# A change to a kernel

A Trainium2 kernel in Tile. Each change is traced through the code before it is run; then its result is given, and at the end why.

## The inputs

From the reference program:

~~~python
D_MODEL = 1024
BATCH = 1
SEQ = 512
DEPTH = 1
HEAD_DIM = 64
NSA_HEADS = 8
NSA_KV_GROUPS = 2
NSA_REP = NSA_HEADS // NSA_KV_GROUPS
SB_HEADS = 8
CMP_BLOCK = 32
CMP_STRIDE = 16
CMP_HIDDEN = 2 * HEAD_DIM
SEL_BLOCK = 64
SEL_TOPK = 8
WINDOW = 512
Q_BLOCK = 128
SEL_Q_CHUNK = 64
D_FF = -(-8 * D_MODEL // (3 * 256)) * 256
RMS_EPS = 1e-6
NEG_INF = -1e30
FORCE_PRIORITY = 1e4
ATTN_SCALE = 1.0 / math.sqrt(HEAD_DIM)
NSA_Q_DIM = NSA_HEADS * HEAD_DIM
NSA_KV_DIM = 6 * NSA_KV_GROUPS * HEAD_DIM
NSA_GATE_DIM = 3 * NSA_HEADS
SB_QKV_DIM = 3 * SB_HEADS * HEAD_DIM
MERGE_DIM = 2 * D_MODEL
D_IN = NSA_Q_DIM + NSA_KV_DIM + NSA_GATE_DIM + SB_QKV_DIM + MERGE_DIM
IN_SPLITS = (NSA_Q_DIM, NSA_Q_DIM + NSA_KV_DIM, NSA_Q_DIM + NSA_KV_DIM + NSA_GATE_DIM,
             NSA_Q_DIM + NSA_KV_DIM + NSA_GATE_DIM + SB_QKV_DIM)
kernel_name = "hybrid_nsa_stickbreaking_gated_block"
_drawn_inputs = setup_inputs
def setup_inputs(seed: int = 0) -> dict:
    key = jax.random.key(seed)
    ks = jax.random.split(key, 20)
    def dense(k, shape, fan_in):
        return jax.random.normal(k, shape, jnp.float32) * (fan_in ** -0.5)
    def gain(k, shape):
        return 1.0 + 0.05 * jax.random.normal(k, shape, jnp.float32)
    L = DEPTH
    cmp_in = CMP_BLOCK * HEAD_DIM
    return {
        "x": jax.random.normal(ks[0], (BATCH, SEQ, D_MODEL), jnp.float32),
        "c": jax.random.normal(ks[1], (BATCH, D_MODEL), jnp.float32),
        "w_ada": dense(ks[2], (L, D_MODEL, 6 * D_MODEL), D_MODEL),
        "b_ada": 0.02 * jax.random.normal(ks[3], (L, 6 * D_MODEL), jnp.float32),
        "norm_mix_g": gain(ks[4], (L, D_MODEL)),
        "w_in": dense(ks[5], (L, D_MODEL, D_IN), D_MODEL),
        "cmp_pos_k": 0.02 * jax.random.normal(ks[6], (L, CMP_BLOCK, HEAD_DIM), jnp.float32),
        "cmp_w1_k": dense(ks[7], (L, cmp_in, CMP_HIDDEN), cmp_in),
        "cmp_w2_k": dense(ks[8], (L, CMP_HIDDEN, HEAD_DIM), CMP_HIDDEN),
        "cmp_pos_v": 0.02 * jax.random.normal(ks[9], (L, CMP_BLOCK, HEAD_DIM), jnp.float32),
        "cmp_w1_v": dense(ks[10], (L, cmp_in, CMP_HIDDEN), cmp_in),
        "cmp_w2_v": dense(ks[11], (L, CMP_HIDDEN, HEAD_DIM), CMP_HIDDEN),
        "w_proj_a": dense(ks[12], (L, NSA_Q_DIM, D_MODEL), NSA_Q_DIM),
        "w_proj_b": dense(ks[13], (L, SB_HEADS * HEAD_DIM, D_MODEL), SB_HEADS * HEAD_DIM),
        "w_out": dense(ks[14], (L, D_MODEL, D_MODEL), D_MODEL),
        "norm_ffn_g": gain(ks[15], (L, D_MODEL)),
        "w_ffn_gate": dense(ks[16], (L, D_MODEL, D_FF), D_MODEL),
        "w_ffn_up": dense(ks[17], (L, D_MODEL, D_FF), D_MODEL),
        "w_ffn_down": dense(ks[18], (L, D_FF, D_MODEL), D_FF),
        "norm_final_g": gain(ks[19], (D_MODEL,)),
    }
def setup_inputs(seed=0):
    import zlib
    import numpy as np
    out = dict(_drawn_inputs(seed))
    spreads = {}
    factors = {'cmp_pos_k': 174.793, 'cmp_pos_v': 28.519}
    for name, (base, spread) in spreads.items():
        noise = np.random.default_rng([zlib.crc32(name.encode()), seed]).standard_normal(out[name].shape)
        drawn = base * np.exp(spread * noise) if base else spread * noise
        out[name] = __import__('jax').numpy.asarray(drawn.astype(out[name].dtype))
    for name, factor in factors.items():
        out[name] = (out[name] * factor).astype(out[name].dtype)
    return out
~~~

## The kernel

This version passes the check below. Parts that the changes do not touch are left out, as marked.

~~~python
from contextlib import ExitStack
import concourse.bass as bass
from concourse import mybir
from concourse.masks import make_identity
F32 = mybir.dt.float32
R = mybir.dt.float32r
AF = mybir.ActivationFunctionType
OP = mybir.AluOpType
S = 512
D = 1024
KT = 8
NT = 4
# ... lines 13 to 18 left out
PLAN = {'SLACK': 30.0,
 'BAG': {'sh': 12,
         'ba': 20,
         'bd': 20,
         'dup': 4,
# ... lines 24 to 45 left out
         'ws': 1},
 'ENG': {'sh': 'PE',
# ... lines 48 to 50 left out
         'ld': 'SP',
# ... lines 52 to 56 left out
         'ws': 'DVE',
# ... lines 58 to 75 left out
         'dup': 'POOL',
# ... lines 77 to 113 left out
 'NC': 3,
# ... lines 115 to 117 left out
class Pace:
# ... lines 119 to 128 left out
    def lat(self, eng, frm):
        return self.LAT.get(eng, {}).get(frm, 60.0)
# ... lines 131 to 154 left out
    def clocked(self, at, work, cols):
        rate = cols / work
        while work > 1e-6:
            tick = int(at // self.TICK)
            speed = 1.0 if self.cols.get(tick - 1, 0.0) >= 3072.0 else 0.5
            part = min(work, max(1.0, (tick + 1) * self.TICK - at) * speed)
            self.cols[tick] = self.cols.get(tick, 0.0) + part * rate
# ... lines 162 to 164 left out
    def note(self, eng, op, args, kw):
        aps = [v for v in list(args) + list(kw.values()) if hasattr(v, "free_size")]
        out, ins = aps[0], aps[1:]
        at = self.t[eng]
        for v in ins:
            e, f = self.ready.get(v.tensor.name, (None, 0.0))
            at = max(at, f + self.lat(eng, e))
        for v in aps:
            if v.space == bass.MemoryType.PSUM:
                e, f = self.seen.get(v.tensor.name, (eng, 0.0))
# ... lines 175 to 218 left out
class Node:
    def __init__(self, engs, fn, deps, alloc, free, keys):
        self.engs, self.fn, self.deps, self.alloc, self.free, self.keys = engs, fn, deps, alloc, free, keys
        self.eng = self.end = None
class Sched:
    SLACK = PLAN['SLACK']
    BAG = PLAN["BAG"]
    ENG = PLAN["ENG"]
    def __init__(self, pace, caps):
        self.pace, self.caps = pace, caps
        self.slots = {k: [] for k in caps}
        self.streams = {k: [] for k in self.ENG}
        self.keys = {}
    def node(self, stream, fn, deps=(), alloc=(), free=(), keys=()):
        e = self.ENG[stream]
        n = Node(e if isinstance(e, tuple) else (e,), fn, [d for d in deps if d is not None], list(alloc), list(free), list(keys))
        self.streams[stream].append(n)
        return n
# ... lines 237 to 240 left out
    def key(self, k):
        self.keys[k] = max(self.pace.t.values())
    def open_at(self, tag):
        live = self.slots[tag]
        n = len(live) - self.caps[tag]
        at, frm = (0.0, None) if n < 0 else sorted(((h.get("end", 1e30), h.get("eng")) for h in live), key=lambda q: q[0])[n]
        return (at, frm) if at < 1e30 else None
    def start_of(self, n, eng):
# ... lines 249 to 254 left out
        for k in n.keys:
            if k not in self.keys:
                return None
            est = max(est, self.keys[k])
# ... lines 259 to 265 left out
    def run(self, until=None):
        while until is None or any(n.end is None for n in until):
            best = {}
            for pr, k in enumerate(self.ENG):
                for n in self.streams[k][:self.BAG.get(k, 1)]:
# ... lines 271 to 276 left out
            est, _, k, n, n.eng = min(best.values(), key=lambda b: b[:2])
# ... lines 278 to 287 left out
def block_kernel(tc, x, c, w_ada, b_ada, norm_mix_g, w_in, cmp_pos_k, cmp_w1_k, cmp_w2_k,
# ... lines 289 to 301 left out
    wg_v, wu_v, wd_v, wo_v = kview(w_gate), kview(w_up), kview(w_down), kview(w_out)
# ... lines 303 to 305 left out
    strm = es.enter_context(tc.tile_pool(name="strm", bufs=2))
# ... lines 307 to 321 left out
    def load_raw(k, n, srcs):
        raw = strm.tile([128, 1024], F32, name="raw", tag="raw", bufs=4)
        v = raw[:, 0:k * n].rearrange("p (k n) -> p k n", n=n)
# ... lines 325 to 341 left out
    def proj(ps, hl, hhi, hlo, ks=range(KT), off=0, t0=0, t1=S):
        ks = list(ks)
# ... lines 344 to 360 left out
    def ada_acc(dst, raw, k0, n):
        for k in range(n):
            kk = k0 + k
            if kk == 0:
                nc.vector.tensor_scalar(dst, raw[:, k], csil[:, 0:1], None, op0=OP.mult)
            else:
                nc.vector.scalar_tensor_tensor(dst, raw[:, k], csil[:, kk:kk + 1], dst, op0=OP.mult, op1=OP.add)
# ... lines 368 to 414 left out
    def bank(tag, bufs=2):
# ... lines 416 to 429 left out
    CH = PLAN['CH']
    def stage_load(q, keys):
        for key, ap, n in (("gmix", norm_mix_g[0], 8), ("bada", b_ada[0], 48), ("gffn", norm_ffn_g[0], 8),
                           ("posk", cmp_pos_k[0].rearrange("j d -> (j d)"), 16),
                           ("posv", cmp_pos_v[0].rearrange("j d -> (j d)"), 16)):
            if key in keys:
# ... lines 436 to 465 left out
    if PLAN["WARM"][0]:
# ... lines 467 to 470 left out
    caps = {"raw": 4, "hl": 3, "q2": 10, "k4": 5, "s": 2, "tp": 2, "acc": 2, "mm": 2, "kp": 2, "sg": 2, "A": 8, "ph": 2,
            "pl": 2, "half": 1, "Rb": 2, "tc": 1, "X": 1, "XH": 1, "vbm": 1, "ada": 1, "cs": 1, "s1": 1, "ar": 8, "cg": 1, "br": 1, "sgt": 2, "S": 2, "M": 1, "pt": 2, "junkf": 1, "o": 2, "wv": 3}
    sd = Sched(pace, caps)
    node = sd.node
    hws = sd.hold("q2") if PLAN["WARM"][0] else None
    ready_n, hold_of = {}, {}
    def load_node(k, n, srcs):
        cell, h = {}, {}
        def ld():
            cell["raw"] = load_raw(k, n, srcs)
        return node("ld", ld, alloc=[("raw", h)]), cell, h
# ... lines 482 to 484 left out
    SPARE = {"vn": (8, []), "k4": (4, ["k4"] * 2), "q2": (2, ["q2"] * 4), "yp": (2, ["s1", "br", "ada"])}
    def conv_spare(srcs, where):
        cell, ld, lc, hraw = {}, *load_node(KT, 128, srcs)
        nk, tags = SPARE[where]
        hs = [(tag, {}) for tag in tags]
        def tiles():
# ... lines 491 to 496 left out
            return [Y["yp"].tile([128, S], R, name="hly", tag=t, bufs=1) for t in ("s0", "s1", "br")] + [
                att.tile([128, S], R, name="hly", tag="adaacc")]
        def hi():
            cell["two"] = [t.rearrange("p (k j n) -> p k j n", k=nk, j=2) for t in tiles()]
            for q, t in enumerate(cell["two"]):
                nc.scalar.activation(t[:, :, 0], lc["raw"][:, q * nk:(q + 1) * nk], AF.Copy)
        def lo():
            for q, t in enumerate(cell["two"]):
                nc.vector.tensor_tensor(t[:, :, 1], lc["raw"][:, q * nk:(q + 1) * nk], t[:, :, 0].bitcast(F32), op=OP.subtract)
        a = node("ca", hi, [ld], alloc=hs, keys=["y"])
        return node("cd", lo, [a], free=[hraw]), cell, {}
    def conv_nodes(k, n, srcs, pre=None):
        cell, hl = {}, {}
        ld, lc, hraw = pre or load_node(k, n, srcs)
        def hi():
            cell["hl"] = strm.tile([128, k, 2, n], R, name="hl", tag="hl", bufs=3)
            nc.scalar.activation(cell["hl"][:, :, 0], lc["raw"], AF.Copy)
        def lo():
            nc.vector.tensor_tensor(cell["hl"][:, :, 1], lc["raw"], cell["hl"][:, :, 0].bitcast(F32), op=OP.subtract)
        return split_nodes(ld, hi, lo, [("hl", hl)], [hraw]), cell, hl
# ... lines 517 to 541 left out
    def k_evac(hs, dst, nm):
        def f(last, cell, hmm):
# ... lines 544 to 551 left out
            for half, dep in ((0, a), (1, b)):
                for j, h in enumerate(hs):
                    def dup(j=j, half=half):
                        t = cell["r"][j].bitcast(F32)
                        nc.gpsimd.dma_start(t[64:128, half], t[0:64, half])
                    ready_n[f"{nm}{h}"], hold_of[f"{nm}{h}"] = node("dup", dup, [dep]), hk4[j]
# ... lines 558 to 600 left out
    def wsmall(name, tag, shape=(64, 128), dt=F32):
        return wk.tile(list(shape), dt, name=name, tag=tag, bufs=1)
    def quad_sum(deps, ps_of, n, htp, then):
# ... lines 604 to 613 left out
        a = node("ba", cp, deps, alloc=[("cs", hcs)])
        return node("bd", add, [a], free=[htp]), cell, hcs
    def compress(which):
# ... lines 617 to 620 left out
        def evac(last, fc, hmm):
# ... lines 622 to 631 left out
            a = node("ea", xa, [last], alloc=[("X", hX)], keys=["wk"])
# ... lines 633 to 655 left out
        def stage2():
# ... lines 657 to 729 left out
            n = node("dup", lambda: nc.gpsimd.dma_start(t[64:128], t[0:64]), [n])
            ready_n["c", which] = n
        return stage1, stage2
    def add_ada(chunk, nh, dst, row, acc_tag, keys=(), rec=None):
        rec = [] if rec is None else rec
        cell, hacc, htp = {"n": None}, {}, {}
        cs = slice(chunk * D + nh * 512, chunk * D + nh * 512 + 512)
        def brow_ld():
            cell["br"] = Y["yp"].tile([128, S], F32, name="brow", tag="br", bufs=1)
            nc.sync.dma_start(cell["br"][0:1], b_ada[0:1, cs])
# ... lines 740 to 755 left out
        def quarter(q):
            if q == 2 and row:
                cell["hb"] = {}
                cell["nb"] = node("ld", brow_ld, alloc=[("br", cell["hb"])], keys=keys)
            ld, lc, hraw = load_node(2, 512, [(0, 2, 0, 512, wada_v[:, q * 2:q * 2 + 2, cs])])
            for k in range(2):
                def acc(k=k):
                    if q == 0 and k == 0:
                        cell["acc"] = att.tile([128, S], F32, name="adaacc", tag="adaacc") if acc_tag == "ada" else qf("adaacc")
                    ada_acc(cell["acc"], lc["raw"][:, k:k + 1], q * 2 + k, 1)
                cell["n"] = node("bd", acc, [cell["n"], ld], alloc=[(acc_tag, hacc)] if q == 0 and k == 0 else [],
                                 free=[hraw] if k else [], keys=keys)
# ... lines 768 to 798 left out
    def fin_nodes(acc_of, last, hacc, write, deps=()):
# ... lines 800 to 804 left out
        return node("fo", lambda: write(acc_of(), cell["hf"]), [a] + list(deps), free=[hacc, hh])
    rb_n = [0]
    def sb_nodes(hd):
        As, hA, mul, cell, hacc = {}, {}, {}, {}, {}
        def stage(i):
# ... lines 810 to 833 left out
            b = node("ex", kp_, [a], alloc=[("kp", hkp)], keys=["wk"])
# ... lines 835 to 837 left out
        for i in PLAN["SBI"]:
# ... lines 839 to 862 left out
    def cmp_nodes(i):
        isl = slice(i * 128, (i + 1) * 128)
        cell, hs, htc, htp, hch = {}, {}, {}, {}, {}
        def s_():
            cs = cell["cs"] = bank("s").rearrange("p (a b n) -> p a b n", b=2, n=32)
            for g in range(2):
                for r in range(4):
                    nc.tensor.matmul(cs[:, r * 2 + g], qa[g * 4 + r][:, isl], kc[:, :, g * 32:g * 32 + 32], start=True, stop=True)
        def st_():
            t = cell["t"] = wk.tile([128, 8, 32], F32, name="tc", tag="tc", bufs=1)
            nc.vector.tensor_tensor(t, cell["cs"][:, :, 1], Dc[:, i:i + 1].to_broadcast([128, 8, 32]), op=OP.add)
            nc.vector.tensor_tensor(t, t, cell["cs"][:, :, 0], op=OP.add)
# ... lines 875 to 909 left out
    def nsa_nodes(i, g, cm):
# ... lines 911 to 914 left out
        for br in range(2):
            Es, hA, c2n, exs, c2s = {}, {}, {}, [], []
            for r in range(4):
# ... lines 918 to 926 left out
                def st_(r=r, br=br, hh=hh):
                    T = cell["T", br, r] = wtile("sg", "T")
# ... lines 929 to 935 left out
                nb = PLAN["CB"][br]
                def c1_(r=r, br=br, ci=ci, nb=nb):
                    cs = slice(ci - 3 * (nb - 1), ci + 1, 3)
# ... lines 939 to 941 left out
                    nc.vector.reciprocal(cg, sums[:, i, cs])
                    nc.vector.tensor_tensor(cg, cg, gat[:, i, cs], op=OP.mult)
# ... lines 944 to 958 left out
            for j in range(i + 1):
# ... lines 960 to 973 left out
                t = node("T", t_, list(c2n.values()), alloc=[("tp", htp)], free=list(hA.values()) if j == i else [])
# ... lines 975 to 987 left out
    Y = {}
# ... lines 989 to 993 left out
    def add_y(m):
        cs = slice(m * 128, m * 128 + 128)
        cell = {}
        cv, pc, hl = conv_nodes(8, 128, [(0, 4, 0, 128, wpa_v[:, :, cs]), (4, 8, 0, 128, wpb_v[:, :, cs])])
        last, hs, hacc, h1 = None, {}, {}, {}
        for k in range(8):
# ... lines 1000 to 1003 left out
            last = node("mm", mm, [last or cv], alloc=[(("s", hs), ("acc", hacc))[k // 4]] if k % 4 == 0 else [],
                        free=[hl] if k == 7 else [], keys=["y"])
        def sig():
            cell["s0"] = Y["yp"].tile([128, S], F32, name="s0", tag="s0", bufs=1)
            nc.scalar.activation(cell["s0"], m0s[0][:, m], AF.Sigmoid)
            cell["s1"] = Y["yp"].tile([128, S], F32, name="s1", tag="s1", bufs=1)
            nc.scalar.activation(cell["s1"], y_p1[m][1]["ps"], AF.Sigmoid)
        def mix():
            s0, s1 = cell["s0"], cell["s1"]
            nc.vector.tensor_tensor(s0, s0, cell["ps", 0], op=OP.mult)
            nc.vector.tensor_tensor(s1, s1, cell["ps", 1], op=OP.mult)
            nc.vector.tensor_tensor(s0, s0, s1, op=OP.add)
            split_act(Y["y"][m][:, 0], Y["y"][m][:, 1], s0)
        n_ymm["last"] = last
        a = node("ea", sig, [y_p1[m][0]], alloc=[("s1", h1)], free=[y_p1[m][2]] + (h_m0 if len(n_y) == KT - 1 else []), keys=["y"])
# ... lines 1019 to 1022 left out
    def x_load(t):
        return node("ld", lambda: nc.sync.dma_start(xt[t], x[t * 128:(t + 1) * 128]))
# ... lines 1025 to 1040 left out
    def vec_nodes(ld, tile, rows_n, c0):
# ... lines 1042 to 1046 left out
        n = node("sh", tr, [ld], alloc=[("tp", htp)])
        return node("c1", lambda: nc.vector.tensor_copy(vec[:, c0:c0 + rows_n], cell["tp"][:, 0:rows_n]), [n], free=[htp])
    def rms_nodes(lds):
        for t, ld in enumerate(lds):
# ... lines 1051 to 1053 left out
            sqs.append(node("ph", sq, [ld], alloc=[("k4", hj)], free=[hj]))
# ... lines 1055 to 1081 left out
    XP = PLAN['XP']
    n_m, n_a, n_hh, n_hl, n_wv = {}, {}, {}, {}, {}
    ada_raw, wv_raw = {}, {}
    def ada_load(ci, q):
        k0, n = CH[ci][:2]
        nk, w, cell, har = 4 // n, n * 128, {}, {}
        def ld():
# ... lines 1089 to 1093 left out
        ada_raw[ci, q] = node("ld", ld, alloc=[("ar", har)]), cell, har
    def wv_load(k):
        cell, hwv = {}, {}
        def ld():
            cell["r"] = sp.tile([128, 512], F32, name="wv", tag="wv", bufs=3)
            nc.sync.dma_start(cell["r"], wi_v[:, k, VB:VB + 512])
        wv_raw[k] = node("ld", ld, alloc=[("wv", hwv)]), cell, hwv
    def ada1_nodes(ci, n_cs, n_vec):
# ... lines 1102 to 1104 left out
        last, late, lds = [None] * par, [], []
        by_dve = [kk for kk in range(KT) if kk not in by_pe]
        nk = 4 // n
        for q in range(KT // nk):
# ... lines 1109 to 1112 left out
            if len(dv) < nk:
                late.append(har)
# ... lines 1115 to 1126 left out
        def cols():
            cell["ps"] = bank("tp")
            for i in range(2):
                for j in range(n):
                    cs = slice(j * 128, (j + 1) * 128)
                    parts = [(ada_raw[ci, kk // nk][1]["r"][:, kk % nk, i, cs], csil[:, kk:kk + 1]) for kk in by_pe]
                    parts += [(cell["acc"][:, b, i, cs], ones[:, 0:1]) for b in range(par)]
# ... lines 1134 to 1141 left out
        m = node("sh", cols, lds + [n_cs] + last, alloc=[("tp", htp)], free=([hacc] if by_dve else []) + late)
# ... lines 1143 to 1180 left out
    for tok in PLAN["LD"]:
# ... lines 1182 to 1190 left out
    for ci in PLAN["BS"]:
        ada1_nodes(ci, n_cs, n_vec)
    cqk = {}
    for tok in PLAN["CA"]:
# ... lines 1195 to 1199 left out
    if PLAN["WARM"][0]:
        wcell, hw = {}, {}
        n = xl[PLAN["WARM"][1]]
        def warm_mm(j):
            if j == 0:
                wcell["ps"] = bank("acc")
            nc.tensor.matmul(wcell["ps"], warm_t[:, 0:128], warm_t, start=(j == 0), stop=(j == PLAN["WARM"][0] - 1))
        for j in range(PLAN["WARM"][0]):
# ... lines 1208 to 1214 left out
    for k, ws in PLAN["MM"]:
        for w in ws:
# ... lines 1217 to 1226 left out
            wdep = {"q": cq[0], "k": ck[0]}.get(w, n_wv[k][0])
            free = ([{"q": cq[2], "k": ck[2]}[w]] if k == KT - 1 else []) if w in ("q", "k") else ([n_wv[k][1]] if w == 3 else [])
            n_pm[w] = node("mm", mm, [n_pm.get(w), wdep, n_hh[k], n_hl[k]], alloc=[(PTAG[w], hps[w])] if k == 0 else [], free=free)
# ... lines 1230 to 1283 left out
    for tok in PLAN["MID"]:
# ... lines 1285 to 1304 left out
    for i in PLAN["NI"]:
# ... lines 1306 to 1309 left out
    def xr_load(half):
# ... lines 1311 to 1314 left out
        n_xr[half] = node("ld", f, keys=["y"])
# ... lines 1316 to 1327 left out
    y_tokens(PLAN["YL"])
# ... lines 1329 to 1359 left out
    def square(t, half, dep, junk_of, alloc=()):
# ... lines 1361 to 1366 left out
    def wrow_vn(view, gidx, half):
        cell = {}
        ld, lc, hraw = load_node(2, 512, [(0, 2, 0, 512, view[:, gidx * 2:gidx * 2 + 2, half * 512:(half + 1) * 512])])
        def hi():
            cell["hl"] = att.tile([128, NT, 4, 2, 64], R, name="hlw", tag="vn").rearrange("p a b c d -> p (a b c d)").rearrange("p (k j n) -> p k j n", k=2, j=2)
            nc.scalar.activation(cell["hl"][:, :, 0], lc["raw"], AF.Copy)
        def lo():
            nc.vector.tensor_tensor(cell["hl"][:, :, 1], lc["raw"], cell["hl"][:, :, 0].bitcast(F32), op=OP.subtract)
        a = node("ca", hi, [ld], keys=["y"])
# ... lines 1376 to 1378 left out
    def token_nodes(view, ngr, half, tags, lhs, dep_of, kp, toks=range(NT), vg=None, then=None):
        cvs = []
        for g in range(ngr):
            cvs.append((wrow_vn if g == vg else wrow)(view, g, half))
            if then is not None and g >= PLAN["G2"]:
# ... lines 1384 to 1387 left out
        for g, t in order:
# ... lines 1389 to 1398 left out
            last[t] = node("mm", mm, [last.get(t), cvs[g][0]] + dep_of(g), alloc=[(tg[t], hps_[t])] if g == 0 else [],
# ... lines 1400 to 1404 left out
    node("rt", lambda: preload(AF.Sqrt), list(n_sig.values()))
# ... lines 1406 to 1457 left out
    def spare_convs():
        for q, where in enumerate(PLAN["FC"][1:]):
            v, p = (wg_v, wu_v)[q % 2], q // 2
            c0 = [(0, KT, 0, 128, v[:, :, p * 128:(p + 1) * 128])]
            spare.append(conv_spare(c0, where) if where != "hl" else conv_nodes(KT, 128, c0))
    for half, toks, tags, kp, wl in PLAN["WP"]:
        if wl == PLAN["FC"][0]:
            spare_convs()
        if wl is not None:
            y_tokens(PLAN["WL"][wl])
        ps, hps_, last = token_nodes(wo_v, 4, half, tags, lambda k: (Y["y"][k][:, 0], Y["y"][k][:, 1]),
                                     lambda g: [n_y[2 * g], n_y[2 * g + 1]], kp, toks, PLAN["VG"] if wl == 1 else None)
        if wl == 1 and PLAN["FC"][0] == 2:
# ... lines 1471 to 1475 left out
    w_done = list(n_h2.values())
    Fp = {}
    mm_last = {}
    n_ah, n_h, ah, al, h, T, n_T, slots = {}, {}, {}, {}, {}, {}, {}, {}
    TAGS = [("acc", "s"), ("acc", "s"), ("mm", "mm"), ("tp", "tp")]
    units = [0]
    def ffn_unit(p, cvs, t0, t1, last_piece):
# ... lines 1483 to 1489 left out
            for k in range(KT):
                def mm(i=i, k=k, wc=wc):
                    if k == 0:
                        cell[i] = bank(tags[i])[:, 0:w]
                    wt = wc["hl"] if "hl" in wc else wc["two"][k * len(wc["two"]) // KT]
                    kk = k if "hl" in wc else k % (KT // len(wc["two"]))
                    mm3(cell[i], wt, h2["hi"][:, k, t0:t1], h2["lo"][:, k, t0:t1], kk, kk, k == 0, k == KT - 1)
                mm_last["n"] = last[i] = node("mm", mm, [last[i] or cv] + ([n_h2[t, k // 4] for t in toks] if p < 2 else []),
                               alloc=[(tags[i], hb[i])] if k == 0 else [], free=[hl] if last_piece and k == KT - 1 else [])
        hsg = {}
        def silu():
            cell["sg"] = Fp["p"].tile([128, S], F32, name="sgt", tag="sgt")[:, t0:t1]
            nc.scalar.activation(cell["sg"], cell[0], AF.Silu)
        def mul():
            nc.vector.tensor_tensor(h_of(p)[:, t0:t1], cell["sg"], cell[1], op=OP.mult)
        a = node("ea", silu, [last[0]], alloc=[("sgt", hsg)], free=[hb[0]], keys=["fp"])
        n_h[p] = n_h.get(p, []) + [node("ed", mul, [a, last[1]], free=[hb[1], hsg])]
        return a
    def h_of(p):
        if p not in h:
            h[p] = Fp["p"].tile([128, S], F32, name="hf", tag=f"h{p}", bufs=1)
        return h[p]
    N11, N12, N21, N22 = ((slice(0, 4), slice(0, 256)), (slice(0, 4), slice(256, 512)),
                          (slice(4, 8), slice(0, 256)), (slice(4, 8), slice(256, 512)))
    def h2f(part, q):
        return h2[part][:, q[0], q[1]].bitcast(F32)
    def token_sums():
        def accum(cell, steps):
            def f():
                s = cell["s"].rearrange("p (k n) -> p k n", k=4)
                for o, i0, i1, op in steps(s):
                    if op is None:
                        nc.vector.scalar_tensor_tensor(o, i0, -1.0, i1, op0=OP.mult, op1=OP.subtract)
                    else:
                        nc.vector.tensor_tensor(o, i0, i1, op=op)
            return f
        def split(nm, cell, dep, free):
            def hi():
                T[nm] = Fp["p"].tile([128, 2, 4, 256], R, name=f"T{nm}", tag=f"T{nm}", bufs=1)
                nc.scalar.activation(T[nm][:, 0], cell["s"].rearrange("p (k n) -> p k n", k=4), AF.Copy)
            def lo():
                nc.vector.tensor_tensor(T[nm][:, 1], cell["s"].rearrange("p (k n) -> p k n", k=4),
                                        T[nm][:, 0].bitcast(F32), op=OP.subtract)
            a = node("th", hi, [dep], keys=["fp"])
            n_T[nm] = node("tl", lo, [a], free=free)
        def diff(cell, a, b):
            def steps(s):
                return [(s, h2f("hi", a), h2f("hi", b), OP.subtract), (s, s, h2f("lo", a), OP.add),
                        (s, s, h2f("lo", b), OP.subtract)]
            def f():
                cell["s"] = Fp["p"].tile([128, 1024], F32, name="ws", tag="S", bufs=2)
                accum(cell, steps)()
            return f
        def nsub(cell, frm, b):
            def steps(s):
                return [(s, frm["s"].rearrange("p (k n) -> p k n", k=4), h2f("hi", b), None), (s, s, h2f("lo", b), OP.subtract)]
            def f():
                if "s" not in cell:
                    cell["s"] = Fp["p"].tile([128, 1024], F32, name="ws", tag="S", bufs=2)
                accum(cell, steps)()
            return f
        c1_, c2_, c3_, h1_, h2_, h3_ = {}, {}, {}, {}, {}, {}
        w = list(n_h2.values())
        a = node("ts", diff(c1_, N11, N12), w, alloc=[("S", h1_)], keys=["fp"])
        split(1, c1_, a, [])
        b = node("ts", nsub(c2_, c1_, N22), [a], alloc=[("S", h2_)], keys=["fp"])
        split(2, c2_, b, [])
        c = node("ts", nsub(c1_, c2_, N21), [b, n_T[1]], keys=["fp"])
        n_T[2].free.append(h2_)
        split(4, c1_, c, [h1_])
        d = node("ts", diff(c3_, N22, N12), w, alloc=[("S", h3_)], keys=["fp"])
        split(3, c3_, d, [h3_])
    def conv_halves(ld, lc, hraw):
        cell, hl = {}, {}
        def hi(k0):
            if k0 == 0:
                cell["hl"] = strm.tile([128, KT, 2, 128], R, name="hl", tag="hl", bufs=3)
            nc.scalar.activation(cell["hl"][:, k0:k0 + 4, 0], lc["raw"][:, k0:k0 + 4], AF.Copy)
        def lo():
            nc.vector.tensor_tensor(cell["hl"][:, :, 1], lc["raw"], cell["hl"][:, :, 0].bitcast(F32), op=OP.subtract)
        n = node("ca", lambda: hi(0), [ld], alloc=[("hl", hl)])
        n = node("ca", lambda: hi(4), [n])
        return node("cd", lo, [n], free=[hraw]), cell, hl
    late = []
    def strassen_unit(p):
        cell, hx, hy, hpt, hsg = {}, {}, {}, {}, {}
        tags = TAGS[units[0] % 4]
        units[0] += 1
        cs = slice(p * 128, (p + 1) * 128)
# ... lines 1579 to 1598 stand in the diff
        wm, hm = {}, {}
        def mhi():
            wm["hl"] = Fp["p"].tile([128, 4, 2, 128], R, name="hlm", tag="M", bufs=1)
            nc.scalar.activation(wm["hl"][:, :, 0], ru["raw"][:, 4:8], AF.Copy)
        def mlo():
            nc.vector.tensor_tensor(wm["hl"][:, :, 1], ru["raw"][:, 4:8], wm["hl"][:, :, 0].bitcast(F32), op=OP.subtract)
        cm = split_nodes(ldu, mhi, mlo, [("M", hm)], [hu])
        last = [None]
        def product(wt, k0, mov, dep, bank_of, first, end, free=(), alloc=()):
            for k in range(4):
                def mm(k=k):
                    if k == 0 and alloc:
                        cell[alloc[0][2]] = bank(alloc[0][0])
                    if mov in T:
                        mh, ml = T[mov][:, 0, k], T[mov][:, 1, k]
                    else:
                        mh, ml = (h2[s_][:, mov[0].start + k, mov[1]] for s_ in ("hi", "lo"))
                    o = bank_of()
                    hl = wt["hl"]
                    nc.tensor.matmul(o, hl[:, k0 + k, 0], mh, start=first and k == 0, stop=False, skip_group_check=True)
                    nc.tensor.matmul(o, hl[:, k0 + k, 0], ml, start=False, stop=False, skip_group_check=True)
                    nc.tensor.matmul(o, hl[:, k0 + k, 1], mh, start=False, stop=k == 3, skip_group_check=True)
                last[0] = node("mm", mm, [last[0]] + dep + ([n_T[mov]] if isinstance(mov, int) else []),
                               alloc=[a[:2] for a in alloc] if k == 0 else [], free=list(free) if k == 3 else [])
            return last[0]
        def X():
            return cell["X"][:, 0:256]
        def Y0():
            return cell["Y"][:, 256:512]
        def Y1():
            return cell["Y"][:, 0:256]
        def pt(i):
            if "pt" not in cell:
                cell["pt"] = Fp["p"].tile([128, 4, 256], F32, name="pt", tag="pt", bufs=2)
            return cell["pt"][:, i]
        def copy(i, src):
            return lambda: nc.scalar.activation(pt(i), src(), AF.Copy)
        def sg(i):
            if "sg" not in cell:
                cell["sg"] = Fp["p"].tile([128, S], F32, name="sgt", tag="sgt")
            return cell["sg"][:, i * 256:(i + 1) * 256]
        p2 = product(wg, 4, N21, [cg], Y0, True, True, [], alloc=[(tags[1], hy, "Y")])
        r2 = node("rd", lambda: nc.scalar.activation(sg(0), Y0(), AF.Copy), [p2], alloc=[("sgt", hsg)], keys=["fp"])
        if late:
            late.pop()()
        p1 = product(wg, 0, N11, [cg], X, True, False, [hlg], alloc=[(tags[0], hx, "X")])
        r1 = node("rd", copy(0, X), [p1], alloc=[("pt", hpt)])
        p5 = product(wa, 0, 1, [ca, r2], Y1, True, False)
        r5 = node("rd", copy(2, Y1), [p5])
        p6 = product(wb, 0, 2, [cb, r1], X, False, False)
        r6 = node("rd", copy(1, X), [p6])
        p3 = product(wb, 4, N22, [r5], Y1, False, True, [hlb])
        p7 = product(wa, 4, 3, [r6], X, False, False, [hla])
        r7 = node("rd", copy(3, X), [p7])
        end_ = {}
        def tail():
            p4 = product(wm, 0, 4, [cm, r7], X, False, True, [hm])
            n_h[p] = [node("ed", m0, [g0, p4], free=[hx]), node("ed", m1, [g1, b], free=[hpt, hsg])]
            end_["p4"] = p4
        def silu(i):
            return lambda: nc.scalar.activation(sg(i), sg(i), AF.Silu)
        def m0():
            nc.vector.scalar_tensor_tensor(h_of(p)[:, 0:256], X(), -1.0, sg(0), op0=OP.mult, op1=OP.mult)
        def m1():
            nc.vector.scalar_tensor_tensor(h_of(p)[:, 256:512], pt(3), -1.0, sg(1), op0=OP.mult, op1=OP.mult)
        a = node("ed", lambda: nc.vector.tensor_tensor(sg(0), pt(0), sg(0), op=OP.add), [r1, r2])
        g0 = node("ea", silu(0), [a])
        a = node("ed", lambda: nc.vector.tensor_tensor(sg(1), pt(1), Y1(), op=OP.add), [r6, p3], free=[hy])
        g1 = node("ea", silu(1), [a])
        b = node("ed", lambda: nc.vector.tensor_tensor(pt(3), pt(3), pt(2), op=OP.add), [r7, r5])
        late.append(tail)
        if p == FT - 1:
            late.pop()()
        return p5, p6, p3, end_, r7
    SLOTS = [("T1", i, 4) for i in range(4)] + [("T2", i, 4) for i in range(4)]
    SLOTS += [(g, i, 8) for g in ("h_hi", "h_lo") for i in range(8)] + [("T4", i, 4) for i in range(4)]
    SLOTS += [(f"h{p}", None, 1) for p in range(FT)]
    def slot(i):
        tag, j, n = SLOTS[i]
        if tag not in slots:
            pl = hp if tag[:2] == "h_" else Fp["p"]
            slots[tag] = pl.tile([128, S] if j is None else [128, n, S], R, name=f"hs_{tag}", tag=tag, bufs=1)
        return slots[tag] if j is None else slots[tag][:, j]
    def split_h(p):
# ... lines 1683 to 1688 left out
        a = node("zh", hi, n_h[p] + [ends_[min(p // 2, 3)], n_ah.get(p - 3)] + ([ends_[4]] if p > 1 else []))
# ... lines 1690 to 1692 left out
    def row_pair():
        if "g2b" not in Fp:
            t = Fp["p"].tile([128, 2 * D], F32, name="g2b", tag="T3", bufs=1)
            Fp["g2b"], Fp["gfb"] = t[:, 0:D], t[:, D:2 * D]
    def ada2_nodes():
        for nh in range(2):
            cs = slice(5 * D + nh * 512, 5 * D + nh * 512 + 512)
            cell, hacc, htp, hbr = {}, {}, {}, {}
            last = None
            def brow(cs=cs, cell=cell):
                cell["br"] = Fp["p"].tile([128, S], F32, name="brow2", tag="o", bufs=2)
                nc.sync.dma_start(cell["br"][0:1], b_ada[0:1, cs])
            nb = node("ld", brow, alloc=[("o", hbr)], keys=["fp"])
            for q in range(4):
                ld, lc, hraw = load_node(2, 512, [(0, 2, 0, 512, wada_v[:, q * 2:q * 2 + 2, cs])])
                for k in range(2):
                    def acc(q=q, k=k, lc=lc, cell=cell):
                        if q == 0 and k == 0:
                            cell["acc"] = Fp["p"].tile([128, S], F32, name="acc2", tag="o", bufs=2)
                        ada_acc(cell["acc"], lc["raw"][:, k:k + 1], q * 2 + k, 1)
                    last = node("bd", acc, [last, ld], alloc=[("o", hacc)] if q == 0 and k == 0 else [],
                                free=[hraw] if k else [], keys=["fp"])
# ... lines 1715 to 1720 left out
            def post(nh=nh, cell=cell):
                row_pair()
                nc.scalar.activation(Fp["g2b"][:, nh * 512:(nh + 1) * 512], cell["ps"], AF.Copy)
# ... lines 1724 to 1729 left out
    first = [(p, *(spare[2 * p:2 * p + 2] or (ffn_conv(p, wg_v), ffn_conv(p, wu_v)))) for p in range(PLAN["NP"])]
    for t0, t1 in PLAN["PIECES"]:
# ... lines 1732 to 1735 left out
    for p in range(PLAN["NP"], PLAN["NC"]):
        a_last = ffn_unit(p, (ffn_conv(p, wg_v), ffn_conv(p, wu_v)), 0, S, True)
    token_sums()
    for p in range(PLAN["NC"], FT):
# ... lines 1740 to 1745 left out
    def gf_load():
        row_pair()
        nc.gpsimd.dma_start(Fp["gfb"], norm_final_g[None, :].to_broadcast([128, D]))
    n_gf = node("dup", gf_load, [mm_last["n"]], keys=["fp"])
    n_fsq, f_ss, f_pre = {}, {}, {}
    n_x2 = {}
    def down_post(half, t, ps, hps_, last):
# ... lines 1753 to 1755 left out
        def mul():
            cell["tmp"] = Fp["p"].tile([128, S], F32, name="dtmp", tag="sgt")
            nc.vector.tensor_tensor(cell["tmp"], ps[t], Fp["g2b"][:, hs], op=OP.mult)
# ... lines 1759 to 1762 left out
        n_fsq[half, t], f_ss[half, t] = square(t, half, n, lambda: Fp["p"].tile([128, S], F32, name="junkf", tag="junkf", bufs=1), "junkf")
        if half == 0:
            f_pre[t] = rms_pre(f_ss[0, t], n_fsq[0, t])
            n_x2[t] = node("bd", lambda: nc.vector.tensor_tensor(x1[0][:, t], x1[0][:, t], Fp["gfb"][:, 0:512], op=OP.mult), [n_fsq[0, t], n_gf])
            return
        n_ri, rc = rms_post(f_pre[t], f_ss[1, t], n_fsq[1, t])
        for hh in range(2):
            ho, oc = {}, {}
            def fo(hh=hh, oc=oc):
                oc["o"] = Fp["p"].tile([128, S], F32, name="o", tag="o", bufs=2)
                if hh == 0:
                    nc.scalar.activation(oc["o"], x1[0][:, t], AF.Copy, scale=rc["ri"])
                else:
                    nc.vector.scalar_tensor_tensor(oc["o"], x1[1][:, t], rc["ri"], Fp["gfb"][:, 512:1024], op0=OP.mult, op1=OP.mult)
# ... lines 1777 to 1780 left out
    for half, tags in enumerate((PLAN["DT0"], PLAN["DT1"])):
        ps, hps_, last = token_nodes(wd_v, FT // 2, half, tags, lambda k: (ah[k], al[k]),
                                     lambda g: [n_ah[2 * g], n_ah[2 * g + 1]], PLAN["KP"][2 + half], then=g2 if half == 0 else None)
# ... lines 1784 to 1800 left out
    yp = ys.enter_context(tc.tile_pool(name="yp", bufs=2, reuse_waits="tile"))
    y = [yp.tile([128, 2, S], R, name=f"y{m}", tag=f"y{m}", bufs=1) for m in range(KT - 1)]
    g1b = yp.tile([128, D], F32, name="g1b", tag="g1b", bufs=1)
    for tag in ("q2", "k4"):
        for h in sd.slots[tag]:
            h.setdefault("end", max(pace.t.values()))
# ... lines 1807 to 1828 left out
    fp = es.enter_context(tc.tile_pool(name="fp", bufs=2, reuse_waits="tile"))
    Fp["p"] = fp
    sd.keys["fp"] = pace.t["ACT"]
# ... lines 1832 to 1857 left out
~~~

## The check

Each version is built for the chip and then run in the instruction-level simulator with its race detector on. The run must end, and the outputs must be finite and agree with the reference within bounds. A version can fail by a data race, a semaphore race, a deadlock, NaN or inf, wrong values, a read of memory that it has not written, or a refusal by the build. The simulator fills memory that was never written with NaN and refuses most reads of bytes that still belong to an earlier tile. Tile gives a tile its slot at its first write; tiles of one tag take their slots in the order in which the code first writes them, while other ready work may be reordered; a deadlock over slots is found when the kernel is built.

## Change 1, to the kernel above

~~~diff
--- before.py
+++ after.py
@@ -1579,20 +1579,24 @@
         ldg, rg, hg = load_node(KT, 128, [(0, KT, 0, 128, wg_v[:, :, cs])])
         ldu, ru, hu = load_node(KT, 128, [(0, KT, 0, 128, wu_v[:, :, cs])])
         sa, sb, hsa, hsb = {}, {}, {}, {}
+        def s13():
+            sa["raw"] = Fp["p"].tile([128, 1024], F32, name="ws", tag="S", bufs=2).rearrange("p (k n) -> p k n", n=128)
+            nc.sync.dma_start(sa["raw"][:, 0:4], wu_v[:, 0:4, cs])
+            nc.sync.dma_start(sa["raw"][:, 4:8], wg_v[:, 0:4, cs])
         def s1():
-            sa["raw"] = Fp["p"].tile([128, 1024], F32, name="ws", tag="S", bufs=2).rearrange("p (k n) -> p k n", n=128)
-            nc.vector.tensor_tensor(sa["raw"][:, 0:4], ru["raw"][:, 0:4], ru["raw"][:, 4:8], op=OP.add)
+            nc.gpsimd.dma_start(sa["raw"][:, 0:4], wu_v[:, 4:8, cs], accum_op=OP.add)
         def s3():
-            nc.vector.tensor_tensor(sa["raw"][:, 4:8], rg["raw"][:, 0:4], ru["raw"][:, 0:4], op=OP.add)
+            nc.gpsimd.dma_start(sa["raw"][:, 4:8], wu_v[:, 0:4, cs], accum_op=OP.add)
         def s2():
             sb["raw"] = Fp["p"].tile([128, 1024], F32, name="ws", tag="S", bufs=2).rearrange("p (k n) -> p k n", n=128)
             nc.vector.tensor_tensor(sb["raw"][:, 0:4], sa["raw"][:, 0:4], rg["raw"][:, 0:4], op=OP.add)
         def s4():
             nc.vector.tensor_tensor(sb["raw"][:, 4:8], sb["raw"][:, 0:4], rg["raw"][:, 4:8], op=OP.add)
         cg, wg, hlg = conv_halves(ldg, rg, {})
-        n1 = node("ws", s1, [ldu] + (list(n_T.values()) if p == PLAN["NC"] else []), alloc=[("S", hsa)], keys=["fp"])
-        n3 = node("ws", s3, [n1, ldg])
-        n2 = node("ws", s2, [n1, ldg], alloc=[("S", hsb)])
+        n13 = node("ld", s13, (list(n_T.values()) if p == PLAN["NC"] else []), alloc=[("S", hsa)], keys=["fp"])
+        n1 = node("dup", s1, [n13])
+        n3 = node("dup", s3, [n1])
+        n2 = node("ws", s2, [n1, n3, ldg], alloc=[("S", hsb)])
         n4 = node("ws", s4, [n2], free=[hg])
         ca, wa, hla = conv_halves(n3, sa, hsa)
         cb, wb, hlb = conv_halves(n4, sb, hsb)
~~~

### Trace

**1. The hunk, in order.**
- `s13` is new. It gives `sa["raw"]` its tile (tag "S", `bufs=2`, 128x1024 F32) and fills both halves with `nc.sync.dma_start`.
- `s1` and `s3` change from DVE adds to `nc.gpsimd.dma_start(..., accum_op=OP.add)` from DRAM.
- `s2` and `s4` keep their bodies.
- `n1 = node("ws", s1, [ldu] ...)` becomes `n13` on "ld" plus `n1` on "dup". `n3` moves to "dup". `n2` gains `n3` as a dependency.
- The "S" allocation for `hsa` moves from stream "ws" to stream "ld".

**2. Are the sums the same?** Before: `sa[0:4] = ru[0:4] + ru[4:8]` and `sa[4:8] = rg[0:4] + ru[0:4]`. After: `wu_v[:, 0:4, cs]` plus `wu_v[:, 4:8, cs]`, and `wg_v[:, 0:4, cs]` plus `wu_v[:, 0:4, cs]`. `load_node(KT, 128, [(0, KT, 0, 128, wu_v[:, :, cs])])` put the same slices into `ru`. Both halves agree, and each destination is 128x4x128 against a source of that shape.

**3. Are the accumulating DMAs legal?** The Trainium skill's DMA page ties accumulation during DMA to the GpSimd queue, and `nc.gpsimd` issues these. Source and destination are DRAM and SBUF, not PSUM, and `sa` is F32. The dtype of the weight view is in lines left out, but it fed an F32 `raw` by way of `load_raw`. No refusal shows here.

**4. Can an accumulate overtake the plain load of the same bytes?** The same page warns that an accumulate beside another unsettled write of its bytes loses data, and that a shared queue does not order them. Here the first write is on SP and the accumulate on POOL, through one tile. Tile tracks that write-after-write pair and generates the semaphore wait. The two accumulates touch disjoint halves, `0:4` and `4:8`. `s2` and both conversions read the tile through tracked accesses. No race is left in these lines.

**5. Who frees the "S" slots?** `conv_halves(n3, sa, hsa)` returns `node("cd", lo, [n], free=[hraw])`, so the scheduler counts `hsa` as ended when the `lo` of `ca` is emitted. That node depends on `n3`, not on `n2`. Yet `s2` reads `sa["raw"][:, 0:4]`. The scheduler's idea of release and Tile's therefore differ: Tile releases a tile after all its accessors, `s2` included. Before the change, what kept them in step? `'ws': 1` in BAG made "ws" strictly ordered: n1(p), n3(p), n2(p), n4(p), n1(p+1). "S" first writes therefore ran sa(p), sb(p), sa(p+1), sb(p+1). With two slots sa(p+1) follows sa(p), whose last reader s2(p) has already been emitted.

**6. Does that order survive?** sa is now allocated on "ld", sb still on "ws". Is there any edge from n2(p) to n13(p+1)? `n13 = node("ld", s13, (list(n_T.values()) if p == PLAN["NC"] else []), alloc=[("S", hsa)], keys=["fp"])`: for p = 4 the dependency list is empty. The key "fp" is set once, when the pool opens. Only `open_at("S")` can hold n13(4) back.

**7. First trip by hand, p = 3 (`'NC': 3`).** n13(3) depends on all of `n_T`. Those nodes release h1, h2 and h3: `n_T[2].free.append(h2_)`, `split(4, c1_, c, [h1_])`, `split(3, c3_, d, [h3_])`. When n13(3) is emitted, both S slots are thus open; sa(3) takes one and the other stays open.

n2(3) must now follow n1(3) and n3(3). These are chained: the load must land, then the first accumulate runs, then n3 is a node depending on n1. The Trainium skill gives each DMA a fixed cost of about 2 µs, so n2(3) lies several microseconds after n13(3).

**8. What can "ld" do meanwhile?** Next in that stream are ldg(4), ldu(4), n13(4). Raw has four slots: `"raw": 4`. ldg(3) and ldu(3) hold two, and the other two are open once unit 2's conversions are done, which the wait for `n_T` favours. Loads issue on SP with no dependency, then n13(4) finds one S slot open: two caps, one live. `min(best.values(), ...)` picks the earliest estimated start, and n13(4) is earlier than n2(3). So first writes run sa(3), sa(4), then sb(3).

**9. Does the scheduler stop there, or Tile?** In the scheduler, n2(3) finds both S slots live. ca(3) needs only n3(3) and an "hl" slot (three exist; cg and ca take two). Its `lo` is emitted and sets hsa(3)'s end, so n2(3) becomes eligible and is emitted third.

In Tile, sb(3) needs a slot held by sa(3) or sa(4).
- sa(3) is released after all accessors, among them s2(3), `nc.vector.tensor_tensor(sb["raw"][:, 0:4], sa["raw"][:, 0:4], ...)`, which is the very instruction waiting for the slot.
- sa(4) is released after s2(4), which first writes sb(4); that comes after sb(3) in tag order.

Neither can go first. This is a cycle over slots.

**10. Could another interleaving avoid it?** If n2(3) were emitted before n13(4), the old order would hold for that unit. At p = 5 the question returns: sb(3)'s slot opens when cb(3)'s `lo` is emitted, and sa(p+1) again competes with a delayed sb(p). At p = FT − 1 no later n13 exists, but one crossing earlier is enough. If BAG lets "ld" look past a waiting node, n13(4) could even precede n13(3) and take a slot that `token_sums` needs, which also jams. Most lines of BAG and lines 1740 to 1745, the loop that calls `strassen_unit`, are left out. A run of the scheduler between units there could prevent the crossing; no printed line shows one.

**11. Remaining places.** `ru` is still read by `mhi` and `mlo` and freed by `cm`. `hg` is still freed by n4. POOL gains two DMAs per unit beside `gf_load`, which waits on `mm_last` and is created later, so nothing there blocks.

**12. Weighing.** Values, engine legality and DMA ordering close. The open fault is that allocation of sa moved to a stream that runs ahead of the one allocating sb, while `hsa` is freed without regard to s2. The forecast is a slot deadlock found at build; the doubt lies in the unseen scheduling lines.

Verdict before the run: it deadlocks (chance of passing: 20 in 100).

### Result

The version deadlocked.

~~~text
DeadlockException: Deadlock detected!
Tile raw_5239 (needed by I-5240, InstDMACopy from kernel.py::212) is waiting for a slot of tag 'raw' (without tag= or offset=, a tile's tag is its name) of pool 'strm' (bufs=4); all of that tag's slots are held by raw_4923, raw_4945, raw_5119, raw_5125.
Tile ws_5222 (needed by I-5223, InstTensorTensor from kernel.py::212) is waiting for a slot of tag 'S' of pool 'fp' (bufs=2); all of that tag's slots are held by ws_5109, ws_5131.
If the tiles on a line above must be live at the same time, raise bufs= for their tag or give some of them another tag.
  line 1858, in kernel: with _tile.TileContext(nc) as tc:
~~~

## Trying a fix

Step 9 found this fault: `ws_5109` and `ws_5131` are likely sa(3) and sa(4), `ws_5222` sb(3), first written by `s2`'s InstTensorTensor; `raw_5239` waits behind it. A repair can order n13(p+1) after n2(p); only freeing `hsa` later would leave sa(4) first into the open slot.

~~~diff
--- before.py
+++ after.py
@@ -1572,4 +1572,5 @@
         return node("cd", lo, [n], free=[hraw]), cell, hl
     late = []
+    s_order = []
     def strassen_unit(p):
         cell, hx, hy, hpt, hsg = {}, {}, {}, {}, {}
@@ -1594,8 +1595,9 @@
             nc.vector.tensor_tensor(sb["raw"][:, 4:8], sb["raw"][:, 0:4], rg["raw"][:, 4:8], op=OP.add)
         cg, wg, hlg = conv_halves(ldg, rg, {})
-        n13 = node("ld", s13, (list(n_T.values()) if p == PLAN["NC"] else []), alloc=[("S", hsa)], keys=["fp"])
+        n13 = node("ld", s13, (list(n_T.values()) if p == PLAN["NC"] else s_order[-1:]), alloc=[("S", hsa)], keys=["fp"])
         n1 = node("dup", s1, [n13])
         n3 = node("dup", s3, [n1])
         n2 = node("ws", s2, [n1, n3, ldg], alloc=[("S", hsb)])
+        s_order.append(n2)
         n4 = node("ws", s4, [n2], free=[hg])
         ca, wa, hla = conv_halves(n3, sa, hsa)
~~~

With n13(p+1) depending on n2(p), tag S is first written as sa(p), sb(p), sa(p+1), and `s2`'s read of sa(p) is emitted before the slot is asked for again. The new edge closes no cycle: n2(p) needs only loads and accumulates of its own unit. The load stream may now stand at n13 while raw slots wait, but those of unit p need nothing behind it. The accumulating DMAs, untried so far, remain the main risk. Chance of passing: 82 in 100.

The patched version passed the check.

The pass confirms that fixing the emission order removes the deadlock; the patched version was not run on a chip. It cures the fault, giving up emission of sa(p+1)'s loads ahead of `s2` of unit p. Loads behind n13(p+1) in "ld" may be held back with them. "n2(p) needs only loads and accumulates of its own unit" is false: `alloc=[("S", hsb)]` also needs an open slot. The early end of `hsa` remains, as in the kernel before the change; for the next unit's sa the new edge covers it, because `s2` of unit p is emitted first. The unit numbers rest on the left-out loop.

## Why change 1 failed

The deciding rule is the check's: tiles of one tag are first written in the code's order, each takes its slot there, and a deadlock over slots is found at build. Before the change, sa and sb were both allocated on "ws", where `'ws': 1` kept each unit's two first writes ahead of the next unit's. That order also covered the early end of `hsa`. The change put sa on "ld" with no edge from n2(p) to n13(p+1), so two sa tiles could hold both slots while `s2`, which reads the first of them, waited for a slot for sb.

On a chip. The build stops while the instructions are being ordered, so no program exists and nothing reaches a chip.

The trace in hindsight. The forecast was right, and by the right cause. Steps 8 and 9 decided it, and step 5 supplied the enabling fact about `hsa`.

Step 6's "Only `open_at("S")` can hold n13(4) back" is too strong: ldg(4) and ldu(4) stand ahead of it in "ld", and where BAG does not let the scheduler look past them, a wait for their raw slots holds it too. Step 5 calls s2(p) the last reader of sa(p), but the conversions of `ca` read that tile as well and may come later; it is the end of `hsa` that accounts for them.

Step 8's claim that `n13(4) is earlier than n2(3)` rested on left-out pace lines, and step 10 on the unprinted lines of BAG and on the left-out lines around the `strassen_unit` loop. The failure, together with the pass of the patched version, bears out that a crossing occurred. That it came at units 3 and 4 is likely, not named by the message. The trace did not foresee the blocked 'raw' load, which adds no separate cause.

To carry over. When a change moves one tile's allocation to another instruction stream while a tile of the same tag stays behind, check that something, a dependency or an in-order stream, still fixes an order of their first writes that the slots can serve, and that each hand-kept release either waits for every reader of the tile or is covered by that order.
